# A change to a kernel

A Trainium2 kernel in raw Bass. Each change is traced through the code before it is run; then its result is given, and at the end why.

## The inputs

From the reference program:

~~~python
D_MODEL = 1024
BATCH = 1
SEQ = 128
DEPTH = 2
DEC_BATCH = 1
DEC_SEQ = 256
PAST_LEN = 128
GRID_W = 64
GDN_HEADS = 4
GDN_DK = 128
GDN_DV = 128
GDN_W = GDN_HEADS * GDN_DV
SHORT_CONV = 5
GDN_CHUNK = 64
GLA_HEADS = 4
GLA_DK = 64
GLA_DV = 128
GLA_KW = GLA_HEADS * GLA_DK
GLA_VW = GLA_HEADS * GLA_DV
GLA_RANK = 16
GLA_TAU = 16.0
GLA_CHUNK = 64
DIFF_HEADS = 4
DIFF_DH = 64
DIFF_VD = 2 * DIFF_DH
DIFF_QW = DIFF_HEADS * 2 * DIFF_DH
DIFF_VW = DIFF_HEADS * DIFF_VD
Q_BLOCK = 128
ROPE_THETA = 10000.0
MIX_W = 512
N_BRANCH = 3
N_EXPERTS = 16
N_GROUPS = 4
GROUP_SIZE = N_EXPERTS // N_GROUPS
TOP_K = 2
D_FF = 512
ALPHA = (2 * DEPTH) ** 0.25
BETA_INIT = (8 * DEPTH) ** -0.25
EPS = 1e-6
IN_SIZES = (3 * GDN_W, GDN_W, 2 * GDN_HEADS, 2 * GDN_HEADS,
            GLA_KW, GLA_KW, GLA_VW, GLA_VW, 2 * GLA_RANK,
            DIFF_QW, DIFF_QW, DIFF_VW, N_BRANCH * D_MODEL)
IN_SPLITS = tuple(sum(IN_SIZES[:i + 1]) for i in range(len(IN_SIZES) - 1))
D_IN = sum(IN_SIZES)
~~~

The reference program's inputs, by name, type and shape:

~~~text
x_prompt: float32 [1, 128, 1024]
x_sample: float32 [1, 256, 1024]
c: float32 [1, 1024]
state_gdn: float32 [1, 2, 2, 4, 128, 128]
state_gla: float32 [1, 2, 2, 4, 64, 128]
cache_k: float32 [1, 2, 128, 4, 128]
cache_v: float32 [1, 2, 128, 4, 128]
c_ctx: float32 [1024]
w_mod: float32 [2, 1024, 6144]
b_mod: float32 [2, 6144]
w_in: float32 [2, 1024, 8240]
gdn_conv: float32 [2, 5, 1536]
gdn_a_log: float32 [2, 2, 4]
gdn_dt_bias: float32 [2, 2, 4]
gdn_norm: float32 [2, 128]
gla_w_gate: float32 [2, 2, 16, 256]
gla_b_gate: float32 [2, 2, 256]
gla_norm: float32 [2, 128]
diff_lambda: float32 [2, 4, 64]
diff_norm: float32 [2, 128]
w_branch: float32 [2, 3, 512, 1024]
w_out: float32 [2, 1024, 1024]
ln_g: float32 [2, 2, 1024]
ln_b: float32 [2, 2, 1024]
router_w: float32 [1024, 16]
router_b: float32 [16]
exp_w_gate: float32 [2, 16, 1024, 512]
exp_w_up: float32 [2, 16, 1024, 512]
exp_w_down: float32 [2, 16, 512, 1024]
~~~

## The kernel

This version passes the check below. Parts that the changes do not touch are left out, as marked.

~~~python
from contextlib import ExitStack
import concourse.bass as bass
import numpy as np
from concourse import mybir
F32 = mybir.dt.float32
U32 = mybir.dt.uint32
ALU = mybir.AluOpType
ACT = mybir.ActivationFunctionType
AX = mybir.AxisListType
P = 128
D = 1024
KC = D // P
DEPTH = 2
SEQ, DEC = 128, 256
T = (SEQ + DEC) // P
TOK = T * P
H = 4
W5 = 512
GLA_DK = 64
HALF = 64
# ... lines 21 to 25 left out
E = 16
NG = 4
ALPHA = (2 * DEPTH) ** 0.25
EPS = 1e-6
TAU = 16.0
DIR = 2
LEVELS = 7
CW = TOK + 2
# ... lines 34 to 40 stand in the diff
    return 0.8 - 0.6 * float(np.exp(-0.3 * l))
def constants():
    k, i = np.arange(P)[:, None], np.arange(P)[None, :]
    same = (k // HALF) == (i // HALF)
    mats = dict(ident=k == i, tri0=k <= i, tri1=k >= i, ones=np.ones((P, P)))
# ... lines 46 to 49 left out
    base = i // HALF * HALF
    for d in range(DIR):
        upto = lambda t: same & ((k <= t) if d == 0 else (k >= t))
        ref = base + (HALF // 2 if d == 0 else HALF // 2 - 1)
        mats[f"sum{d}"] = upto(i)
# ... lines 55 to 60 stand in the diff
    cols["sel"] = sel
    e, f = np.arange(4)[:, None], np.arange(4)[None, :]
    cols["before"] = np.broadcast_to((f < e).astype(np.float32).reshape(1, 16), (P, 16))
    pos = np.arange(DEC)
    inv = np.float32(10000.0) ** (-np.arange(0, 32, 2, dtype=np.float32) / np.float32(32))
    rot = np.zeros((DEC, 2, 2, 2, 16), np.float32)
    for half, where in enumerate((pos // 64, pos % 64)):
# ... lines 68 to 71 left out
    at, where = 0, {}
# ... lines 73 to 75 left out
    return np.ascontiguousarray(np.concatenate(list(cols.values()), axis=1), np.float32), where
# ... lines 77 to 88 left out
def program(nc, a, consts, y_prompt, y_sample, new_gdn, new_gla, new_k, new_v):
    order = weight_stream()
    place = {key: n for n, key in enumerate(order)}
    _, cwhere = constants()
    with ExitStack() as ctx:
        def sb(name, width, parts=P):
            return ctx.enter_context(nc.sbuf_tensor(name, [parts, width], F32))
        sems = {}
        def sem(name):
            if name not in sems:
                sems[name] = ctx.enter_context(nc.semaphore(name))
            return sems[name]
        cst = sb("cst", sum(w for _, w in cwhere.values()))
        x = sb("x", T * D)
        xt = sb("xt", KC * TOK)
# ... lines 104 to 110 stand in the diff
        rbias = sb("rbias", E)
        wsmall = sb("wsmall", DEPTH * KC * 48)
        convrow = sb("convrow", DEPTH * P, 12 * TAPS)
        convc = sb("convc", 12 * TAPS)
# ... lines 115 to 125 stand in the diff
        tail = shared[:, 10752:13312]
        lnp, mtmp = tail[:, 0:2 * D], tail[:, 2 * D:]
        mrow = late[:, T * D:T * D + 2 * W5]
        ckv = tail[:, 0:2 * W5]
        u_gdn = shared[:, 6144:13312]
        u_gla = shared[:, 0:6144]
        u_att = proj
        banks = [ctx.enter_context(nc.psum_tensor(f"bank{b}", [P, W5], F32)) for b in range(8)]
        bank_full = [sem(f"bank{b}_full") for b in range(8)]
        bank_free = [sem(f"bank{b}_free") for b in range(8)]
        slot_in = [sem(f"slot{s}_in") for s in range(RING)]
        def c(name, a0=None, a1=None):
            at, w = cwhere[name]
            return cst[:, at + (a0 or 0):at + (w if a1 is None else a1)]
        def fan(ap, n):
            return ap.unsqueeze(1).broadcast_to([ap.shape[0], n, ap.shape[-1]])
        def wide(ap, w):
            return ap.unsqueeze(2).broadcast_to([ap.shape[0], ap.shape[1], w])
        xv = x[:, :].rearrange("p (t d) -> p t d", t=T)
        xtv = xt[:, :].rearrange("p (k t) -> p k t", k=KC)
# ... lines 146 to 154 left out
        yacc = proj[:, T * D:].rearrange("p (t d) -> p t d", t=T)
        ktok = late[:, 0:T * W5].rearrange("p (t w) -> p t w", t=T)
        vtok = late[:, T * W5:2 * T * W5].rearrange("p (t w) -> p t w", t=T)
        dqv = late[:, 0:T * W5].rearrange("p (t w) -> p t w", t=T)
        dkv = late[:, T * W5:2 * T * W5].rearrange("p (t w) -> p t w", t=T)
        dvv = late[:, 2 * T * W5:].rearrange("p (t w) -> p t w", t=T)
        mg = late[:, 0:T * D].rearrange("p (t d) -> p t d", t=T)
        ov = otok[:, :].rearrange("p (t w) -> p t w", t=T)
        ring_in = [ring[:, s * CHUNK_W:(s + 1) * CHUNK_W].rearrange("p (k n) -> p k n", k=KC) for s in range(RING)]
# ... lines 164 to 175 stand in the diff
        chunk_end = {}
        def take(pe, key):
            b = turn[0] % 8
            turn[0] += 1
# ... lines 180 to 199 stand in the diff
            at = (d * len(GD) + GD[name]) * W5
            return u_gdn[:, at:at + W5] if h is None else u_gdn[:, at + h * P:at + (h + 1) * P]
        def square(m):
# ... lines 203 to 226 left out
        def dp(s):
            return u_att[:, 3584 + s * KEYS:3584 + (s + 1) * KEYS]
        def dw(i):
# ... lines 230 to 235 stand in the diff
            act.wait_ge(sem("conv_done"), l * 12 + m + 1)
            act.activation(qk[:, m, 0:CW], conv_out(m), ACT.Silu).then_inc(sem("silu_done"), 1)
        def gate_in(act, name, l, v):
# ... lines 239 to 244 stand in the diff
        def branch_ot(act, l, br):
            for h in range(H):
                ps, free = full(act, ("ot", l, br, h))
                act.activation(ot[:, br * 4 + h, :], ps[:, 0:TOK], ACT.Copy).then_inc(free, 1)
        block = ctx.enter_context(nc.Block())
        def batch(l, p, d):
# ... lines 251 to 256 stand in the diff
            pe.transpose(ps[:, 0:16], crow[0:16, :], c("ident")[0:16, 0:16]).then_inc(ready, 1)
            drained(pe, "cond")
            scv = scol[:, :].rearrange("p (c k) -> p k c", c=2)
            def tokens_product(key, l, w_of, width=W5, scale_key=None):
                for t in range(T):
                    ps, ready = take(pe, (key, l, t))
# ... lines 263 to 266 left out
            def transpose_x(l, which):
# ... lines 268 to 278 left out
                drained(pe, ("xt", l, which, KC - 1))
# ... lines 280 to 286 left out
            def modulation(l, first):
                for j in range(first, first + 7):
                    if j < first + 6:
                        ps, ready = take(pe, ("mod", l, j))
                        slot = arrived(pe, ("mod", l, j))
# ... lines 292 to 312 left out
            for l in range(DEPTH):
# ... lines 314 to 318 left out
                for m in range(12):
                    ps, ready = take(pe, ("qkv", l, m))
                    slot = arrived(pe, ("qkv", l, m // 4))
# ... lines 322 to 337 left out
                for name in ("z",):
                    slot = arrived(pe, (name, l, 0))
# ... lines 340 to 516 left out
                for name in ("dq", "dk", "dv"):
                    slot = arrived(pe, (name, l, 0))
# ... lines 519 to 567 left out
                for s in range(3):
                    for half in range(2):
                        slot = arrived(pe, ("merge", l, 2 * s + half))
                        tokens_product(("mergel", 2 * s + half), l, lambda k: ring_in[slot][:, k, :])
                        chunk_end["merge", l, 2 * s + half] = (("mergel", 2 * s + half), l, T - 1)
                    slot = arrived(pe, ("branch", l, s))
# ... lines 574 to 583 left out
                for k in range(KC):
                    ps, ready = take(pe, ("mixt", l, k))
                    if k == 0:
                        drained(pe, ("branch", l, 2, T - 1, 1))
                        pe.wait_ge(sem("mixed"), l + 1)
# ... lines 589 to 591 left out
                drained(pe, ("mixt", l, KC - 1))
                for half in range(2):
                    slot = arrived(pe, ("out", l, half))
# ... lines 595 to 598 left out
                ps, ready = take(pe, ("router", l))
                pe.wait_ge(sem("router_in"), 32)
                for t in range(T):
                    for k in range(KC):
# ... lines 603 to 642 stand in the diff
            sp.dma_start(cst[:, :], consts).then_inc(sem("consts_in"), 16)
            sp.dma_start(crow[0:8, :], a["c_ctx"].rearrange("(k p) -> k p", p=P)).then_inc(sem("cond_in"), 16)
            sp.dma_start(crow[8:16, :], a["c"].rearrange("b (k p) -> (b k) p", p=P)).then_inc(sem("cond_in"), 16)
            sp.dma_start(xv[:, 0, :], a["x_prompt"][0]).then_inc(sem("x_in"), 16)
            sp.dma_start(xv[:, 1:3, :], a["x_sample"][0].rearrange("(t p) d -> p t d", p=P)).then_inc(sem("x_in"), 16)
            rows = lambda w: w.rearrange("(k p) n -> p k n", p=P)
            source = {
# ... lines 650 to 660 left out
            def load(key, e=None):
                name, l, j = key
                slot = place[key] % RING
                dst = (ring_dn if name in ("branch", "down") else ring_in)[slot]
                sp.dma_start(dst, source[name](l, j if e is None else e)).then_inc(slot_in[slot], 16)
            def reusable(key):
                n = place[key] - RING
                if n < 0:
# ... lines 669 to 676 stand in the diff
                for key in order[place["mod", l, 0]:place["gate", l, 0]]:
                    if key[0] == "mod":
                        j = key[2]
                        if l or j > 1:
                            drained(sp, ("mod", l, j - 2) if j > 1 else ("mod", l - 1, 10 + j))
                        sp.dma_start(brow[0:2, j % 2 * W5:(j % 2 + 1) * W5],
                                     a["b_mod"][l, j * W5:(j + 1) * W5].partition_broadcast(2))\
                            .then_inc(sem(f"bias_row{j % 2}_in"), 16)
                    reusable(key)
                    load(key)
# ... lines 687 to 696 stand in the diff
            def link(ins):
                steps[0] += 1
                ins.then_inc(sem("pool_steps"), 1)
                pool.wait_ge(sem("pool_steps"), steps[0])
            for l in range(DEPTH):
                pin = sem(f"params{l}_in")
# ... lines 703 to 724 left out
            link(pool.memset(s_gla[:, :], 0.0))
            pool.wait_ge(sem("gate_w_in"), 64)
            link(pool.memset(small[:, 1000:1001], 0.0))
            pool.memset(small[:, 1001:1002], 0.0).then_inc(sem("fixed_set"), 1)
            for l in range(DEPTH):
                if l:
                    pool.wait_ge(sem("mixed"), l)
                for at in (0, 130, 388):
                    ins = pool.memset(qk[:, :, at:at + 2], 0.0)
                    if at == 388:
                        ins.then_inc(sem("pads"), 1)
                def ln_params(which):
                    if which:
# ... lines 738 to 740 left out
                    for i, name in enumerate(("ln_g", "ln_b")):
                        pool.dma_start(lnp[:, i * D:(i + 1) * D], a[name][l, which].partition_broadcast(P)).then_inc(sem("ln_in"), 16)
# ... lines 743 to 765 left out
                for p, tiles in enumerate(PAIRS):
                    for d, t in enumerate(tiles):
# ... lines 768 to 778 left out
                        pool.tensor_tensor(gd(d, "m").rearrange("p (h i) -> p h i", h=H), fan(c("ident"), H),
                                           wide(col(BETA + t * 8 + d * 4, 4), P), ALU.mult).then_inc(sem("gdn_rows"), 1)
# ... lines 781 to 796 left out
                for d in range(DIR):
                    for hh in range(2):
                        if l:
                            full(pool, ("gla_inter", l - 1, 2, d, 1))
                        rows_ = slice(hh * 64, hh * 64 + 64)
# ... lines 802 to 811 left out
                for d in range(DIR):
                    drained(pool, ("gla_ds", l, 0, d, 1))
                    for hh in range(2):
                        rows_ = slice(hh * 64, hh * 64 + 64)
# ... lines 816 to 834 left out
        def _(act):
            steps = [0]
            def link(ins):
                steps[0] += 1
                ins.then_inc(sem("act_steps"), 1)
                act.wait_ge(sem("act_steps"), steps[0])
# ... lines 841 to 853 left out
            for l in range(DEPTH):
# ... lines 855 to 859 left out
                            act.wait_ge(sem("mixed"), l)
# ... lines 861 to 923 left out
                for p in range(3):
# ... lines 925 to 939 left out
                    for hh in range(2):
                        ins = act.activation(gl_qz[hh * 64:hh * 64 + 64, hh * W5:(hh + 1) * W5], ps[hh * 64:hh * 64 + 64, :], ACT.Copy)
# ... lines 942 to 953 left out
                act.activation(col(LAM, 2), col(LAM, 2), ACT.Exp).then_inc(sem("lam_exp"), 1)
                for t in range(T + 1):
                    ps, free = full(act, ("kt", l, t))
                    act.activation(dk_all[:, :, t * P:(t + 1) * P], ps[:, :].rearrange("p (h i) -> p h i", h=H), ACT.Copy).then_inc(free, 1)
                for t in range(T):
# ... lines 959 to 963 left out
                    for s in range(2):
                        ins = act.activation(u_att[s * 64:s * 64 + 64, s * W5:(s + 1) * W5], ps[s * 64:s * 64 + 64, :], ACT.Copy)
                    ins.then_inc(free, 1)
                    nk = P if t == 0 else KEYS
                    for hh in range(H + 1):
                        if hh < H:
                            n = (l * T + t) * H + hh
                            for s in range(2):
                                ps, free = full(act, ("sc", l, t, hh, s))
                                act.wait_ge(sem("neg_max"), 2 * n + s + 1)
                                act.activation(dp(s)[:, 0:nk], ps[:, 0:nk], ACT.Exp, bias=col(NM + s, 1), scale=DH ** -0.5,
                                               accum_out=col(SUMP + s, 1)).then_inc(free, 1)
                        if hh:
# ... lines 977 to 981 left out
                            act.activation(dwt(n % 2)[:, 0:nk], ps[:, 0:nk], ACT.Copy).then_inc(free, 1)
                branch_root(act, l, 2)
                branch_ot(act, l, 2)
                for s in range(3):
                    for half in range(2):
                        for t in range(T):
# ... lines 988 to 992 left out
                            act.activation(mg[:, t, half * W5:(half + 1) * W5], ps[:, :], ACT.Sigmoid).then_inc(free, 1)
                for k in range(KC):
                    ps, free = full(act, ("mixt", l, k))
                    act.activation(xtv[:, k, :], ps[:, 0:TOK], ACT.Copy).then_inc(free, 1)
                root(RS, T, "ln", l * 2 + 1)
# ... lines 998 to 1007 stand in the diff
            steps = [0]
            def link(ins):
                steps[0] += 1
                ins.then_inc(sem("dve_steps"), 1)
                dve.wait_ge(sem("dve_steps"), steps[0])
            def layer_norm(l, which):
                n = l * 2 + which
                for t in range(T):
                    for half in range(2):
                        ins = dve.bn_stats(col(ST + half * 6, 6), xv[:, t, half * W5:(half + 1) * W5])
                        link(ins)
                    link(dve.bn_aggr(col(MV + 2 * t, 2), col(ST, 12)))
                    ins = dve.tensor_scalar(col(RS + t, 1), col(MV + 2 * t + 1, 1), EPS, None, ALU.add)
                    if t < T - 1:
                        link(ins)
                ins.then_inc(sem("ln_var"), 1)
# ... lines 1024 to 1030 left out
                for t in range(T):
                    dve.tensor_tensor(xv[:, t, :], xv[:, t, :], lnp[:, D:2 * D], ALU.add).then_inc(sem("x_ready"), 1)
            def modulate(l, which):
                shift, scale = (0, 8) if which == 0 else (24, 32)
                for k in range(KC):
# ... lines 1036 to 1038 left out
                    dve.tensor_scalar(xtv[:, k, SEQ:], ps[:, SEQ:TOK], modv[:, scale + k, 1:2], modv[:, shift + k, 1:2],
                                      ALU.mult, ALU.add).then_inc(free, 1)
            def finish(l, br):
# ... lines 1042 to 1045 left out
                dve.tensor_scalar(col(SS, 12), col(SS, 12), 1.0 / P, EPS, ALU.mult, ALU.add).then_inc(sem("branch_var"), 1)
# ... lines 1047 to 1056 left out
            def mod_out(l, i):
# ... lines 1058 to 1060 left out
                dst = modt[:, i * 8:(i + 1) * 8]
# ... lines 1062 to 1078 left out
            for l in range(DEPTH):
# ... lines 1080 to 1085 left out
                for m in range(12):
# ... lines 1087 to 1091 left out
                    for k in range(1, TAPS):
                        ins = dve.scalar_tensor_tensor(out=tmp, in0=qk[:, m, k:k + CW], scalar=convc[:, 12 * k + m:12 * k + m + 1],
# ... lines 1094 to 1107 left out
                for m in range(8):
                    if m < 4:
                        ins = dve.scalar_tensor_tensor(out=qk[:, m, 0:CW], in0=qk[:, m, 0:CW], scalar=P ** -0.5, in1=qnorm(m),
                                                       op0=ALU.mult, op1=ALU.mult)
                    else:
                        ins = dve.tensor_tensor(qk[:, m, 0:CW], qk[:, m, 0:CW], qnorm(m), ALU.mult)
# ... lines 1114 to 1219 left out
                for p, tiles in enumerate(PAIRS):
# ... lines 1221 to 1241 left out
                    for step in range(2):
                        for d, t in enumerate(tiles):
# ... lines 1244 to 1254 left out
                            for hp in range(2):
                                for hh in range(2):
                                    rr, cc = slice(hh * 64, hh * 64 + 64), slice(hp * 256 + hh * P, hp * 256 + hh * P + P)
                                    g0 = (d * 2 + hp) * 2 + ch
                                    ins = dve.scalar_tensor_tensor(out=s[rr, cc], in0=s[rr, cc], scalar=gla_gt(p)[rr, g0:g0 + 1],
# ... lines 1260 to 1317 left out
                for s in range(3):
                    for t in range(T):
                        for half in range(2):
# ... lines 1321 to 1323 left out
                            if s == 0:
                                dve.tensor_tensor(mix[:, t, cut], mg[:, t, cut], ps[:, :], ALU.mult).then_inc(free, 1)
                                drained(dve, ("branch", l, s, t, half))
                            else:
                                dve.tensor_tensor(tmp, mg[:, t, cut], ps[:, :], ALU.mult).then_inc(free, 1)
                                drained(dve, ("branch", l, s, t, half))
                                ins = dve.tensor_tensor(mix[:, t, cut], mix[:, t, cut], tmp, ALU.add)
                                if s == 2 and t == T - 1 and half == 1:
                                    ins.then_inc(sem("mixed"), 1)
                                else:
                                    link(ins)
                for half in range(2):
                    for t in range(T):
# ... lines 1337 to 1339 left out
                        drained(dve, (("outl", half), l, t))
# ... lines 1341 to 1345 left out
                sc, bi, cm, eq, rk, gs, gr = (RTR + at for at in (0, 48, 96, 288, 480, 528, 540))
# ... lines 1347 to 1359 left out
                    link(dve.tensor_tensor(b3, b3, fan(c("before"), n), ALU.mult))
# ... lines 1361 to 1364 left out
                link(dve.tensor_tensor(col(bi, 48), col(bi, 48), col(rk, 48), ALU.mult))
                link(dve.tensor_reduce(col(gs, 12), col(bi, 48).rearrange("p (g f) -> p g f", f=4), AX.X, ALU.add))
                ranks(gs, T, gr)
                link(dve.tensor_scalar(col(gr, 12), col(gr, 12), 0.5, None, ALU.is_lt))
                link(dve.tensor_tensor(col(sc, 48), col(sc, 48), col(rk, 48), ALU.mult))
                link(dve.tensor_tensor(col(sc, 48).rearrange("p (g f) -> p g f", f=4), col(sc, 48).rearrange("p (g f) -> p g f", f=4),
# ... lines 1371 to 1396 stand in the diff
_INS = ["x_prompt", "x_sample", "c", "state_gdn", "state_gla", "cache_k", "cache_v", "c_ctx", "w_mod", "b_mod", "w_in",
        "gdn_conv", "gdn_a_log", "gdn_dt_bias", "gdn_norm", "gla_w_gate", "gla_b_gate", "gla_norm", "diff_lambda",
        "diff_norm", "w_branch", "w_out", "ln_g", "ln_b", "router_w", "router_b", "exp_w_gate", "exp_w_up", "exp_w_down"]
_OUTS = [("y_prompt", (1, SEQ, D)), ("y_sample", (1, DEC, D)), ("new_gdn", (1, DEPTH, 2, H, P, P)),
# ... lines 1401 to 1414 left out
~~~

## The check

Each version is built for the chip and then run in the instruction-level simulator with its race detector on. The run must end, and the outputs must be finite and agree with the reference within bounds. A version can fail by a data race, a semaphore race, a deadlock, NaN or inf, wrong values, a read of memory that it has not written, or a refusal by the build. The simulator fills memory that was never written with NaN and refuses most reads of bytes that still belong to an earlier tile. The race detector takes semaphore waits and drains, with what follows from them, as order. Queue order serves between TensorE's matmuls and transposes, except in the row-tile case below; on another engine it does not order a compute instruction's write after an earlier compute instruction's read, whatever the distance. It also counts as data races, when nothing orders them, two engines on one PSUM bank and 32-partition quadrant, reads included; two matmuls from different row tiles of one tiling mode into one bank and quadrant; and two Pool instructions in which different Q7 cores both read or both write the same 16 partitions, the cores being counted from each operand's start partition. A wait on an engine's compute instruction covers its earlier compute instructions. Most reads of SBUF or PSUM bytes last written under another tensor's name are refused, padding included.

## Change 1, to the kernel above

~~~diff
--- before.py
+++ after.py
@@ -34,7 +34,10 @@
 COL = (0, SEQ + 2, SEQ + 2 + P)
 IN_COL = dict(qkv=0, z=1536, ba=2048, gqk=2064, gv=2576, r=3088, lr=3600, dq=3632, dk=4144, dv=4656, merge=5168)
 RING = 3
-LOOP_BANKS = 7
+SLOTS = 64
+MORE = TOK * 2 // SLOTS
+LOOP_BANKS = 6
+EP = E + 2
 CHUNK_W = KC * W5
 PAIRS = ((0, 0), (1, 2), (2, 1))
 def lam_init(l):
@@ -55,6 +58,8 @@
         mats[f"rel{d}"] = upto(i).astype(float) - upto(ref).astype(float)
         mats[f"tail{d}"] = same.astype(float) - upto(i).astype(float)
     cols = {n: np.asarray(m, np.float32) for n, m in mats.items()}
+    cols["before_token"] = (k < i).astype(np.float32)
+    cols["slots"] = np.broadcast_to(np.arange(TOK, dtype=np.float32)[None, :], (P, TOK))
     cols["chunks"] = (k // HALF == np.arange(2)[None, :]).astype(np.float32)
     sel = np.zeros((P, 2 * P), np.float32)
     sel[0, :P], sel[1, P:] = 1.0, 1.0
@@ -104,7 +109,6 @@
         ring = sb("ring", RING * CHUNK_W)
         gate = sb("gate", 2 * D)
         modt = sb("modt", 48 * 2)
-        brow = sb("brow", 2 * W5)
         crow = sb("crow", P, 16)
         scol = sb("scol", 16)
         router = sb("router", KC * E)
@@ -115,11 +119,12 @@
         par = sb("par", DEPTH * 656)
         wgate = sb("wgate", DEPTH * W5, 33)
         lrt = sb("lrt", TOK, 33)
-        small = sb("small", 1100)
+        small = sb("small", 1062 + 408)
         s_gdn = sb("s_gdn", DIR * W5)
         s_gla = sb("s_gla", 2 * DIR * W5)
         qkvp = sb("qkvp", 12 * 390)
         otok = sb("otok", T * W5)
+        brow = otok[:, 0:2 * W5]
         shared = sb("shared", 13312)
         late = shared[:, 0:4608]
         proj = shared[:, 4608:10752]
@@ -164,12 +169,22 @@
         ring_dn = [ring[:, s * CHUNK_W:(s + 1) * CHUNK_W].rearrange("p (m n) -> p m n", m=4) for s in range(RING)]
         smv = wsmall[:, :].rearrange("p (l k n) -> p l k n", l=DEPTH, k=KC)
         rtv = router[:, :].rearrange("p (k e) -> p k e", k=KC)
-        ag = late[:, 0:4 * TOK].rearrange("p (m t) -> p m t", m=4)
-        hact = late[:, 4 * TOK:8 * TOK].rearrange("p (m t) -> p m t", m=4)
+        htok = proj[:, 0:T * D].rearrange("p (t d) -> p t d", t=T)
+        hot = late[:, 0:384].rearrange("p (t u s) -> p t u s", t=T, u=2)
+        hotg = late[:, 384:768].rearrange("p (t u s) -> p t u s", t=T, u=2)
+        xg = [late[:, 768 + v * W5:1280 + v * W5] for v in range(2)]
+        ag = [late[:, 1792 + v * 256:2048 + v * 256] for v in range(2)]
+        hact = [late[:, 2304 + v * 256:2560 + v * 256] for v in range(2)]
+        oe, hott = late[:, 2816:3840], late[:, 3840:4224]
+        m_hot = qkvp[:, 0:192].rearrange("p (t s) -> p t s", t=T)
+        m_hotg = qkvp[:, 192:384].rearrange("p (t s) -> p t s", t=T)
+        m_xg, m_ag, m_hact = qkvp[:, 384:896], qkvp[:, 896:1152], qkvp[:, 1152:1408]
+        m_oe, m_hott = qkvp[:, 1408:2432], qkvp[:, 2432:2816]
+        jobs = ctx.enter_context(nc.sbuf_tensor("jobs", [1, 32], mybir.dt.int32))
         def col(at, n):
             return small[:, at:at + n]
         BETA, GG, GC, TOTC, EGC, ETOT, ETAIL, BEGC = (24 * n for n in range(8))
-        AB, EXPA, LAM, LPROD, SS, RS, NM, SUMP, RP, ST, MV, RTR = 192, 216, 224, 228, 360, 376, 392, 396, 400, 404, 428, 440
+        AB, EXPA, LAM, LPROD, SS, RS, NM, SUMP, RP, ST, MV, RTR, JOB = 192, 216, 224, 228, 360, 376, 392, 396, 400, 404, 428, 440, 1062
         filled = [0] * 8
         fills = {}
         turn = [0]
@@ -180,20 +195,19 @@
             if filled[b]:
                 pe.wait_ge(bank_free[b], filled[b])
             filled[b] += 1
-            fills[key] = (b, filled[b])
+            fills[key] = (b, filled[b], 0)
             return banks[b], bank_full[b]
-        def value(n, e, step):
-            return n if e is None else e * step + n
         def full(eng, key, e=None):
-            b, n = fills[key]
-            eng.wait_ge(bank_full[b], value(n, e, 2))
+            b, n, turn_ = fills[key]
+            eng.wait_ge(bank_full[b], n if e is None else e * turn_ + n)
             return banks[b], bank_free[b]
-        def drained(eng, key, e=None):
-            b, n = fills[key]
-            eng.wait_ge(bank_free[b], value(n, e, 2))
+        def drained(eng, key, e=None, back=0):
+            b, n, turn_ = fills[key]
+            eng.wait_ge(bank_free[b], n - back * turn_ if e is None else e * turn_ + (n - back * turn_))
         def arrived(eng, key, e=None):
             n = place[key]
-            eng.wait_ge(slot_in[n % RING], value(16 * (n // RING + 1), e, 16))
+            first = 16 * (n // RING + 1)
+            eng.wait_ge(slot_in[n % RING], first if e is None else e * 32 + first)
             return n % RING
         GD = dict(dt=0, a=1, lt=2, m=3, x=4, xt=5, y=6)
         def gd(d, name, h=None):
@@ -230,6 +244,20 @@
             return u_att[:, 4352 + i * KEYS:4352 + (i + 1) * KEYS]
         def dwt(i):
             return u_att[:, 5120 + i * KEYS:5120 + (i + 1) * KEYS]
+        MORE_FILLS = 6
+        more_full = [sem(f"more{b}_full") for b in range(2)]
+        more_free = [sem(f"more{b}_free") for b in range(2)]
+        MORE_KEYS = ["xg", "hott", "gate", "up", "down0", "down1"] + [(t, half) for t in range(T) for half in range(2)]
+        def more_at(key):
+            k = MORE_KEYS.index(key)
+            return k % 2, k // 2 + 1
+        def more_filled(eng, key, n):
+            b, use = more_at(key)
+            eng.wait_ge(more_full[b], n * MORE_FILLS + (MORE_FILLS + use))
+            return banks[LOOP_BANKS + b], more_free[b]
+        def more_drained(eng, key, n):
+            b, use = more_at(key)
+            eng.wait_ge(more_free[b], n * MORE_FILLS + (MORE_FILLS + use))
         def level_count(l, p, d, v):
             return ((l * 3 + p) * LEVELS + v) * DIR + d + 1
         def silu(act, l, m):
@@ -239,6 +267,7 @@
             for t in range(T):
                 ps, free = full(act, (name, l, t))
                 act.activation(v[:, t, :], ps[:, :], ACT.Silu).then_inc(free, 1)
+        chosen = col(RTR + 480, 48)
         def branch_root(act, l, br):
             act.wait_ge(sem("branch_var"), l * 3 + br + 1)
             act.activation(col(SS, 12), col(SS, 12), ACT.Sqrt).then_inc(sem("branch_std"), 1)
@@ -251,6 +280,9 @@
             return (l * 3 + p) * 2 + d
         @block.tensor
         def _(pe):
+            for b in range(2):
+                pe.sem_inc(more_full[b], MORE_FILLS)
+                pe.sem_inc(more_free[b], MORE_FILLS)
             pe.wait_ge(sem("consts_in"), 16)
             pe.wait_ge(sem("cond_in"), 32)
             ps, ready = take(pe, "cond")
@@ -603,40 +635,128 @@
                         mm = pe.matmul(ps[:, t * E:(t + 1) * E], xtv[:, k, t * P:(t + 1) * P], rtv[:, k, :],
                                        start=(k == 0), stop=(k == KC - 1))
                 mm.then_inc(ready, 1)
+                for t in range(T):
+                    for half in range(2):
+                        ps, ready = take(pe, ("htok", l, t, half))
+                        for k in range(4):
+                            mm = pe.transpose(ps[:, k * P:(k + 1) * P], xtv[:, half * 4 + k, t * P:(t + 1) * P], c("ident"))
+                        mm.then_inc(ready, 1)
+                drained(pe, ("htok", l, T - 1, 1))
+                ps, ready = take(pe, ("places", l))
+                pe.wait_ge(sem("chosen"), l + 1)
+                for t in range(T):
+                    for t2 in range(t + 1):
+                        pe.matmul(ps[:, t * E:(t + 1) * E], c("before_token" if t2 == t else "ones"),
+                                  chosen[:, t2 * E:(t2 + 1) * E], start=(t2 == 0), stop=(t2 == t))
+                for t in range(T):
+                    mm = pe.matmul(ps[:, T * E:(T + 1) * E], c("ones"), chosen[:, t * E:(t + 1) * E],
+                                   start=(t == 0), stop=(t == T - 1))
+                mm.then_inc(ready, 1)
+                def gather(ps, choice):
+                    for k in range(KC):
+                        for t in range(T):
+                            mm = pe.matmul(ps[:, k * SLOTS:(k + 1) * SLOTS], htok[:, t, k * P:(k + 1) * P], choice(t),
+                                           start=(t == 0), stop=(t == T - 1))
+                    return mm
+                def hidden(ps, slot, tokens_):
+                    for m in range(4):
+                        for k in range(KC):
+                            mm = pe.matmul(ps[:, m * SLOTS:(m + 1) * SLOTS], ring_in[slot][:, k, m * P:(m + 1) * P],
+                                           tokens_[:, k * SLOTS:(k + 1) * SLOTS], start=(k == 0), stop=(k == KC - 1))
+                    return mm
+                def down(ps, rows_, slot, half, act_):
+                    for m in range(4):
+                        mm = pe.matmul(ps[rows_, :], act_[:, m * SLOTS:(m + 1) * SLOTS],
+                                       ring_dn[slot][:, m, half * W5:(half + 1) * W5], start=(m == 0), stop=(m == 3))
+                    return mm
                 base = list(filled)
-                names = [("gatep", l, m) for m in range(4)] + [("upp", l, m) for m in range(4)]
-                names += [("downp", l, t, half) for t in range(T) for half in range(2)]
+                names = [("xg", l, 0), ("xg", l, 1), ("hott", l), ("gatep", l, 0), ("upp", l, 0), ("downp", l, 0, 0), ("downp", l, 0, 1),
+                         ("gatep", l, 1), ("upp", l, 1), ("downp", l, 1, 0), ("downp", l, 1, 1)]
+                names += [("back", l, t, half) for t in range(T) for half in range(2)]
                 for i, key in enumerate(names):
                     b = i % LOOP_BANKS
-                    fills[key] = (b, base[b] + i // LOOP_BANKS + 1)
-                for name, last in (("gate", names[3]), ("up", names[7]), ("down", names[13])):
-                    chunk_end[name, l, 0] = last
-                with pe.Fori(0, E) as e:
+                    fills[key] = (b, base[b] + i // LOOP_BANKS + 1, -(-(len(names) - b) // LOOP_BANKS))
+                for v in range(2):
+                    chunk_end["gate", l, v], chunk_end["up", l, v] = ("gatep", l, v), ("upp", l, v)
+                    chunk_end["down", l, v] = ("downp", l, v, 1)
+                with pe.Fori(0, E // 2) as i:
                     def open_bank(key):
-                        b, n = fills[key]
-                        pe.wait_ge(bank_free[b], e * 2 + (n - 1))
+                        b, n, turn_ = fills[key]
+                        pe.wait_ge(bank_free[b], i * turn_ + (n - 1))
                         return banks[b], bank_full[b]
-                    for name, fill in (("gate", "gatep"), ("up", "upp")):
-                        slot = arrived(pe, (name, l, 0), e)
-                        for m in range(4):
-                            ps, ready = open_bank((fill, l, m))
-                            for k in range(KC):
-                                mm = pe.matmul(ps[:, 0:TOK], ring_in[slot][:, k, m * P:(m + 1) * P], xtv[:, k, :],
-                                               start=(k == 0), stop=(k == KC - 1))
-                            mm.then_inc(ready, 1)
-                    slot = arrived(pe, ("down", l, 0), e)
-                    for m in range(4):
-                        drained(pe, ("upp", l, m), e)
+                    for v in range(2):
+                        ps, ready = open_bank(("xg", l, v))
+                        if v == 0:
+                            pe.wait_ge(sem("choices"), i + (l * (E // 2 + 1) + 1))
+                        gather(ps, lambda t: hot[:, t, v, :]).then_inc(ready, 1)
+                    ps, ready = open_bank(("hott", l))
+                    for t in range(T):
+                        mm = pe.transpose(ps[:, t * P:(t + 1) * P], hotg[:, t, :, :].rearrange("p u s -> p (u s)"), c("ident"))
+                    mm.then_inc(ready, 1)
+                    for v in range(2):
+                        drained(pe, ("xg", l, v), i)
+                        for name, fill in (("gate", "gatep"), ("up", "upp")):
+                            slot = arrived(pe, (name, l, v), i)
+                            ps, ready = open_bank((fill, l, v))
+                            hidden(ps, slot, xg[v]).then_inc(ready, 1)
+                        slot = arrived(pe, ("down", l, v), i)
+                        drained(pe, ("upp", l, v), i)
+                        for half in range(2):
+                            ps, ready = open_bank(("downp", l, v, half))
+                            down(ps, slice(v * SLOTS, (v + 1) * SLOTS), slot, half, hact[v]).then_inc(ready, 1)
+                    drained(pe, ("hott", l), i)
+                    for v in range(2):
+                        for half in range(2):
+                            drained(pe, ("downp", l, v, half), i)
                     for t in range(T):
                         for half in range(2):
-                            ps, ready = open_bank(("downp", l, t, half))
-                            for m in range(4):
-                                mm = pe.matmul(ps[:, :], hact[:, m, t * P:(t + 1) * P],
-                                               ring_dn[slot][:, m, half * W5:(half + 1) * W5],
-                                               start=(m == 0), stop=(m == 3))
-                            mm.then_inc(ready, 1)
+                            ps, ready = open_bank(("back", l, t, half))
+                            pe.matmul(ps[:, :], hott[:, t * P:(t + 1) * P], oe[:, half * W5:(half + 1) * W5],
+                                      start=True, stop=True).then_inc(ready, 1)
                 for b in range(LOOP_BANKS):
-                    filled[b] += 2 * E
+                    filled[b] += E // 2 * -(-(len(names) - b) // LOOP_BANKS)
+                for b in (LOOP_BANKS, LOOP_BANKS + 1):
+                    pe.wait_ge(bank_free[b], filled[b])
+                pe.wait_ge(sem("jobs_listed"), l + 1)
+                count = pe.value_load(jobs[0:1, 30:31], min_val=0, max_val=MORE)
+                with pe.If(count > 0):
+                    before = pe.value_load(jobs[0:1, 31:32], min_val=0, max_val=MORE)
+                    with pe.Fori(0, count) as j:
+                        n = before + j
+                        def more_bank(key):
+                            b, use = more_at(key)
+                            pe.wait_ge(more_free[b], n * MORE_FILLS + (MORE_FILLS + use - 1))
+                            return banks[LOOP_BANKS + b], more_full[b]
+                        def more_arrived(s):
+                            pe.wait_ge(sem(f"more_chunk{s}_in"), n * 16 + 16)
+                            return (place["gate", l, 0] + s) % RING
+                        pe.wait_ge(sem("more_choices"), n + 1)
+                        ps, ready = more_bank("xg")
+                        ps2, ready2 = more_bank("hott")
+                        gather(ps, lambda t: m_hot[:, t, :]).then_inc(ready, 1)
+                        for t in range(T):
+                            mm = pe.transpose(ps2[0:SLOTS, t * P:(t + 1) * P], m_hotg[:, t, :], c("ident"))
+                        mm.then_inc(ready2, 1)
+                        more_drained(pe, "xg", n)
+                        for s, name in enumerate(("gate", "up")):
+                            slot = more_arrived(s)
+                            ps, ready = more_bank(name)
+                            hidden(ps, slot, m_xg).then_inc(ready, 1)
+                        slot = more_arrived(2)
+                        more_drained(pe, "up", n)
+                        for half in range(2):
+                            ps, ready = more_bank(f"down{half}")
+                            down(ps, slice(0, SLOTS), slot, half, m_hact).then_inc(ready, 1)
+                        for key in ("hott", "down0", "down1"):
+                            more_drained(pe, key, n)
+                        for t in range(T):
+                            for half in range(2):
+                                ps, ready = more_bank((t, half))
+                                pe.matmul(ps[:, :], m_hott[0:SLOTS, t * P:(t + 1) * P], m_oe[0:SLOTS, half * W5:(half + 1) * W5],
+                                          start=True, stop=True).then_inc(ready, 1)
+                        for half in range(2):
+                            more_drained(pe, (T - 1, half), n)
+                pe.sem_inc(sem("experts_done"), 1)
                 turn[0] = 0
         @block.sync
         def _(sp):
@@ -669,8 +789,8 @@
                     return
                 name, l, j = order[n]
                 if name in ("gate", "up", "down"):
-                    b, first = fills[chunk_end[name, l, 0]]
-                    sp.wait_ge(bank_full[b], first + 2 * (E - 1))
+                    b, first, turn_ = fills[chunk_end[name, l, j % 2]]
+                    sp.wait_ge(bank_full[b], first + turn_ * (E // 2 - 1))
                 else:
                     full(sp, chunk_end[order[n]])
             for l in range(DEPTH):
@@ -687,10 +807,30 @@
                 for name in ("gate", "up", "down"):
                     reusable((name, l, 0))
                     load((name, l, 0))
-                with sp.Fori(0, E - 1) as e:
-                    for name in ("gate", "up", "down"):
-                        full(sp, chunk_end[name, l, 0], e)
-                        load((name, l, 0), e + 1)
+                with sp.Fori(0, E // 2 - 1) as i:
+                    for v in range(2):
+                        for name in ("gate", "up", "down"):
+                            full(sp, chunk_end[name, l, v], i)
+                            load((name, l, v), i * 2 + (v + 1))
+                for name in ("gate", "up", "down"):
+                    reusable((name, l, E - 1))
+                    load((name, l, E - 1))
+                for name in ("gate", "up", "down"):
+                    b, first, turn_ = fills[chunk_end[name, l, 1]]
+                    sp.wait_ge(bank_full[b], first + turn_ * (E // 2 - 1))
+                sp.wait_ge(sem("jobs_listed"), l + 1)
+                count = sp.value_load(jobs[0:1, 30:31], min_val=0, max_val=MORE)
+                with sp.If(count > 0):
+                    before = sp.value_load(jobs[0:1, 31:32], min_val=0, max_val=MORE)
+                    with sp.Fori(0, count) as j:
+                        e = sp.value_load(jobs[0:1, bass.ds(j, 1)], min_val=0, max_val=E - 1)
+                        for s, (name, key) in enumerate((("gate", "gate"), ("up", "up"), ("down", "down1"))):
+                            b, use = more_at(key)
+                            sp.wait_ge(more_full[b], (before + j) * MORE_FILLS + use)
+                            slot = (place["gate", l, 0] + s) % RING
+                            dst = (ring_dn if name == "down" else ring_in)[slot]
+                            sp.dma_start(dst, source[name](l, e)).then_inc(sem(f"more_chunk{s}_in"), 16)
+                sp.wait_ge(sem("experts_done"), l + 1)
         @block.gpsimd
         def _(pool):
             steps = [0]
@@ -998,10 +1138,38 @@
                 gates_out(l, 1)
                 ps, free = full(act, ("router", l))
                 act.activation(col(RTR, 48), ps[:, 0:48], ACT.Sigmoid).then_inc(free, 1)
-                with act.Fori(0, E) as e:
-                    for m in range(4):
-                        ps, free = full(act, ("gatep", l, m), e)
-                        act.activation(ag[:, m, :], ps[:, 0:TOK], ACT.Silu).then_inc(free, 1)
+                for t in range(T):
+                    for half in range(2):
+                        ps, free = full(act, ("htok", l, t, half))
+                        act.activation(htok[:, t, half * W5:(half + 1) * W5], ps[:, :], ACT.Copy).then_inc(free, 1)
+                with act.Fori(0, E // 2) as i:
+                    for v in range(2):
+                        ps, free = full(act, ("xg", l, v), i)
+                        act.activation(xg[v], ps[:, :], ACT.Copy).then_inc(free, 1)
+                    ps, free = full(act, ("hott", l), i)
+                    act.activation(hott, ps[:, 0:TOK], ACT.Copy).then_inc(free, 1)
+                    for v in range(2):
+                        rows_ = slice(v * SLOTS, (v + 1) * SLOTS)
+                        ps, free = full(act, ("gatep", l, v), i)
+                        act.activation(ag[v], ps[:, 0:256], ACT.Silu).then_inc(free, 1)
+                        for half in range(2):
+                            ps, free = full(act, ("downp", l, v, half), i)
+                            act.activation(oe[rows_, half * W5:(half + 1) * W5], ps[rows_, :], ACT.Copy).then_inc(free, 1)
+                act.wait_ge(sem("jobs_listed"), l + 1)
+                count = act.value_load(jobs[0:1, 30:31], min_val=0, max_val=MORE)
+                with act.If(count > 0):
+                    before = act.value_load(jobs[0:1, 31:32], min_val=0, max_val=MORE)
+                    with act.Fori(0, count) as j:
+                        n = before + j
+                        ps, free = more_filled(act, "xg", n)
+                        act.activation(m_xg, ps[:, :], ACT.Copy).then_inc(free, 1)
+                        ps, free = more_filled(act, "hott", n)
+                        act.activation(m_hott[0:SLOTS, :], ps[0:SLOTS, 0:TOK], ACT.Copy).then_inc(free, 1)
+                        ps, free = more_filled(act, "gate", n)
+                        act.activation(m_ag, ps[:, 0:256], ACT.Silu).then_inc(free, 1)
+                        for half in range(2):
+                            ps, free = more_filled(act, f"down{half}", n)
+                            act.activation(m_oe[0:SLOTS, half * W5:(half + 1) * W5], ps[0:SLOTS, :], ACT.Copy).then_inc(free, 1)
                 root(RS, T, "ln", l * 2 + 2)
         @block.vector
         def _(dve):
@@ -1371,26 +1539,96 @@
                                        wide(col(gr, 12), 4), ALU.mult))
                 link(dve.tensor_reduce(col(RS, T), col(sc, 48).rearrange("p (t e) -> p t e", t=T), AX.X, ALU.add))
                 link(dve.reciprocal(col(RS, T), col(RS, T)))
-                link(dve.tensor_tensor(col(sc, 48).rearrange("p (t e) -> p t e", t=T), col(sc, 48).rearrange("p (t e) -> p t e", t=T),
-                                       wide(col(RS, T), E), ALU.mult))
-                link(dve.memset(proj[:, T * D:2 * T * D], 0.0))
-                gates3 = col(sc, 48).rearrange("p (t e) -> p t e", t=T)
-                with dve.Fori(0, E) as e:
-                    for m in range(4):
-                        drained(dve, ("gatep", l, m), e)
-                        ps, free = full(dve, ("upp", l, m), e)
-                        dve.tensor_tensor(hact[:, m, :], ag[:, m, :], ps[:, 0:TOK], ALU.mult).then_inc(free, 1)
+                gates = col(cm, T * EP).rearrange("p (t e) -> p t e", t=T)
+                places = col(cm + T * EP, T * EP).rearrange("p (t e) -> p t e", t=T)
+                link(dve.memset(col(cm, T * EP), 0.0))
+                link(dve.memset(col(cm + T * EP, T * EP), -1.0))
+                link(dve.tensor_tensor(gates[:, :, 0:E], col(sc, 48).rearrange("p (t e) -> p t e", t=T), wide(col(RS, T), E), ALU.mult))
+                dve.tensor_scalar(chosen, col(sc, 48), 0.0, None, ALU.is_gt).then_inc(sem("chosen"), 1)
+                dve.memset(proj[:, T * D:2 * T * D], 0.0)
+                ps, free = full(dve, ("places", l))
+                dve.wait_ge(sem("chosen"), l + 1)
+                link(dve.scalar_tensor_tensor(out=col(bi, 48), in0=ps[:, 0:48], scalar=1.0, in1=chosen, op0=ALU.add, op1=ALU.mult))
+                link(dve.tensor_scalar(places[:, :, 0:E], col(bi, 48).rearrange("p (t e) -> p t e", t=T), -1.0, None, ALU.add))
+                num, mor, inc = (small[0:1, RTR + at:RTR + at + E] for at in (0, 16, 32))
+                dve.tensor_copy(num, ps[0:1, 48:64]).then_inc(free, 1)
+                drained(dve, ("places", l))
+                link(dve.tensor_scalar(mor, num, float(SLOTS), None, ALU.is_gt))
+                for s in range(2, TOK // SLOTS):
+                    link(dve.scalar_tensor_tensor(out=mor, in0=num, scalar=float(SLOTS * s), in1=mor, op0=ALU.is_gt, op1=ALU.add))
+                link(dve.tensor_tensor_scan(inc, c("ones")[0:1, 0:E], mor, 0.0, ALU.mult, ALU.add))
+                ja, jb = (small[0:1, at:at + MORE * E].rearrange("p (j e) -> p j e", j=MORE) for at in (JOB, JOB + 192))
+                idx = c("slots")[0:1, 0:MORE]
+                link(dve.tensor_tensor(ja, fan(inc, MORE), wide(idx, E), ALU.is_le))
+                link(dve.tensor_tensor(jb, ja, fan(mor, MORE), ALU.mult))
+                je, jc = small[0:1, JOB + 384:JOB + 396], small[0:1, JOB + 396:JOB + 408]
+                link(dve.tensor_reduce(je, ja, AX.X, ALU.add))
+                link(dve.tensor_scalar(je, je, float(E - 1), None, ALU.min))
+                link(dve.tensor_reduce(jc, jb, AX.X, ALU.add))
+                link(dve.tensor_tensor(jc, idx, jc, ALU.subtract))
+                link(dve.tensor_scalar(jc, jc, 1.0, float(SLOTS), ALU.add, ALU.mult))
+                link(dve.tensor_scalar(jc, jc, float(TOK - SLOTS), 0.0, ALU.min, ALU.max))
+                total = small[0:1, 1060:1061]
+                if l == 0:
+                    link(dve.memset(total, 0.0))
+                else:
+                    dve.wait_ge(sem("experts_done"), l)
+                link(dve.tensor_copy(jobs[0:1, 0:MORE], je))
+                link(dve.tensor_copy(jobs[0:1, MORE:2 * MORE], jc))
+                link(dve.tensor_copy(jobs[0:1, 31:32], total))
+                dve.tensor_copy(jobs[0:1, 30:31], inc[:, E - 1:E]).then_inc(sem("jobs_listed"), 1)
+                link(dve.tensor_tensor(total, total, inc[:, E - 1:E], ALU.add))
+                def choices(i):
+                    for v in range(2):
+                        ins = dve.tensor_tensor(hot[:, :, v, :], fan(c("slots", 0, SLOTS), T),
+                                                places[:, :, bass.ds(i * 2 + v, 1)].broadcast_to([P, T, SLOTS]), ALU.is_equal)
+                    ins.then_inc(sem("hot"), 1)
+                    dve.wait_ge(sem("hot"), i + (l * (E // 2 + 1) + 1))
+                    for v in range(2):
+                        ins = dve.tensor_tensor(hotg[:, :, v, :], hot[:, :, v, :],
+                                                gates[:, :, bass.ds(i * 2 + v, 1)].broadcast_to([P, T, SLOTS]), ALU.mult)
+                    ins.then_inc(sem("choices"), 1)
+                choices(0)
+                with dve.Fori(0, E // 2) as i:
+                    for v in range(2):
+                        drained(dve, ("gatep", l, v), i)
+                        ps, free = full(dve, ("upp", l, v), i)
+                        dve.tensor_tensor(hact[v], ag[v], ps[:, 0:256], ALU.mult).then_inc(free, 1)
+                    full(dve, ("hott", l), i)
+                    choices(i + 1)
                     for t in range(T):
                         for half in range(2):
                             ycut = yacc[:, t, half * W5:(half + 1) * W5]
-                            b, n = fills["downp", l, t, half]
-                            dve.wait_ge(bank_free[b], e * 2 + (n - 2))
-                            ps, free = full(dve, ("downp", l, t, half), e)
-                            dve.scalar_tensor_tensor(out=ycut, in0=ps[:, :], scalar=gates3[:, t, bass.ds(e, 1)],
-                                                     in1=ycut, op0=ALU.mult, op1=ALU.add).then_inc(free, 1)
-                for t in range(T):
-                    b, n = fills["downp", l, t, 1]
-                    dve.wait_ge(bank_free[b], n + 2 * (E - 1))
+                            drained(dve, ("back", l, t, half), i, back=1)
+                            ps, free = full(dve, ("back", l, t, half), i)
+                            dve.tensor_tensor(ycut, ycut, ps[:, :], ALU.add).then_inc(free, 1)
+                for t in range(T):
+                    for half in range(2):
+                        drained(dve, ("back", l, t, half), back=1 - E // 2)
+                count = dve.value_load(jobs[0:1, 30:31], min_val=0, max_val=MORE)
+                with dve.If(count > 0):
+                    before = dve.value_load(jobs[0:1, 31:32], min_val=0, max_val=MORE)
+                    with dve.Fori(0, count) as j:
+                        n = before + j
+                        e = dve.value_load(jobs[0:1, bass.ds(j, 1)], min_val=0, max_val=E - 1)
+                        first = dve.value_load(jobs[0:1, bass.ds(j + MORE, 1)], min_val=0, max_val=TOK - SLOTS)
+                        dve.tensor_tensor(m_hot, fan(c("slots")[:, bass.ds(first, SLOTS)], T),
+                                          places[:, :, bass.ds(e, 1)].broadcast_to([P, T, SLOTS]), ALU.is_equal)\
+                            .then_inc(sem("more_hot"), 1)
+                        dve.wait_ge(sem("more_hot"), n + 1)
+                        dve.tensor_tensor(m_hotg, m_hot, gates[:, :, bass.ds(e, 1)].broadcast_to([P, T, SLOTS]), ALU.mult)\
+                            .then_inc(sem("more_choices"), 1)
+                        more_drained(dve, "gate", n)
+                        ps, free = more_filled(dve, "up", n)
+                        dve.tensor_tensor(m_hact, m_ag, ps[:, 0:256], ALU.mult).then_inc(free, 1)
+                        for t in range(T):
+                            for half in range(2):
+                                ycut = yacc[:, t, half * W5:(half + 1) * W5]
+                                ps, free = more_filled(dve, (t, half), n)
+                                dve.tensor_tensor(ycut, ycut, ps[:, :], ALU.add).then_inc(free, 1)
+                        for half in range(2):
+                            more_drained(dve, (T - 1, half), n)
+                for t in range(T):
                     link(dve.tensor_tensor(yacc[:, t, :], yacc[:, t, :], gatev[:, min(t, 1), :], ALU.mult))
                     link(dve.scalar_tensor_tensor(out=xv[:, t, :], in0=xv[:, t, :], scalar=ALPHA, in1=yacc[:, t, :], op0=ALU.mult, op1=ALU.add))
                 layer_norm(l, 1)
~~~

### Trace

1. The diff, in order.
 - Constants: LOOP_BANKS 7 to 6, SLOTS=64, MORE=384*2//64=12, EP=18.
 - New constant columns `before_token` (128) and `slots` (384).
 - `brow` loses its own tensor and becomes `otok[:, 0:1024]`; `small` grows to 1470.
 - Expert buffers: `htok` in `proj`; `hot`, `hotg`, `xg`, `ag`, `hact`, `oe`, `hott` in `late`; `m_*` in `qkvp[:, 0:2816]`; a new int32 `jobs`.
 - Helpers: `fills` triples, `back`, `e * 32`; `more_full`/`more_free` pairs on banks 6 and 7.
 - PE: token transposes, `places`, a loop of 8 expert pairs, a conditional job loop, `experts_done`.
 - SP: paired loads, the last expert, job loads, a wait on `experts_done`.
 - ACT: copies and Silu for both loops. DVE: places, job list, choices, accumulation.
 - The printed diff has no hunk inside the Pool block.

2. Space. Added words per partition: 512 + 370 + 32 = 914; removed: 1024. The total shrinks. `late` use ends at 4224 of 4608, `m_hott` at 2816 of 4680. This closes.

3. Loop banks. 17 names over 6 banks give turns 3,3,3,3,3,2. xg0 b0, xg1 b1, hott b2, gate0 b3, up0 b4, down00 b5, down01 b0, gate1 b1, up1 b2, down10 b3, down11 b4, then back on b5,b0,b1,b2,b3,b4. `open_bank` waits `i * turn_ + (n - 1)`. On bank 0 at i=0 with base f the waits are f, f+1, f+2; at i=4, f+12 to f+14; at i=7, f+21 to f+23. Then `filled` grows by 24, which matches 8*3. This closes; no cycle appears, since each bank's previous user is drained by ACT or DVE before PE's next need.

4. Weights. Gate of expert 0 waits 16*(n//3+1); v=1 has a place three later, so 16 more; pair i adds 32. SP loads experts 1 to 14 in seven trips, then expert 15 after `reusable`, whose chunk is expert 14's (v=0, trip 7): `first + turn_ * 7`. Sixteen loads per slot. This closes.

5. Choices. Per layer 9 calls. PE waits `i + (l*9 + 1)`: 1 for i=0, 8 for i=7, 10 at the start of layer 1. May `choices(i + 1)` overwrite `hot` while PE still reads it? `full(dve, ("hott", l), i)` waits on a PE instruction after both gathers, and that covers them. The last call uses i=8, indices 16 and 17, inside EP=18, where gates are 0 and places -1. This closes.

6. Pair buffers. `xg`, `ag`, `hact`, `hott` and `oe` are rewritten only after a fill that PE issues after the reads of the previous trip; for `ag`, PE passes `drained(pe, ("upp", l, v), i)` first. Two halves of `oe` are filled at partitions 0-63 and 64-127, and both drains precede the back matmuls. Accumulation uses `back=1`, so the previous add on that tile has finished. This closes.

7. Job list. Are `jobs` bytes read before being written? Entries 0 to 11, 12 to 23, 30 and 31 are written before or by the copy that increments `jobs_listed`; DVE's own read follows a `link` on a later instruction. In layer 1 the rewrite waits `experts_done`. Offsets clip at 384-64=320. This closes.

8. Job banks. Each semaphore starts at 6 from `pe.sem_inc`. Job n's use u needs `n*6 + 6 + u - 1` free; keys alternate banks, six each. SP's wait `n*6 + use` means the previous job's fill. Banks 6 and 7 are first drained of older fills through `bank_free`. This closes.

9. `brow` in `otok`. Could a bias DMA hit `otok` while a branch still uses it? For layer 1, SP waits `experts_done` at the end of layer 0. For the second half of the modulation, the place in the stream (`weight_stream`) is left out, so nothing is held against it.

10. `qkvp` as the home of `m_*`. Its other users include `qk`, 12 blocks of 390 columns. The only Pool writer printed is `for at in (0, 130, 388): ins = pool.memset(qk[:, :, at:at + 2], 0.0)`, preceded by `if l: pool.wait_ge(sem("mixed"), l)`. Is layer 1's memset ordered after layer 0's job loop?

11. `mixed` reaches 1 at DVE's `mix` add for s=2, t=2, half=1 in layer 0, before the output projection, router and experts. The job loop then writes `m_hot` (columns 0-191), `m_hotg` (192-383), `m_xg` (384-895) and so on to 2816. Pads of block 0 lie at 0-1, 130-131, 388-389; those of block 1 at 390-391, 520-521, 778-779; blocks 2 to 6 lie inside too, and block 7 partly. So pad columns and job buffers overlap.

12. Does another Pool wait order them? Pool's printed waits late in a layer concern the GLA fills, which precede `mixed`. `ln_params(1)` has hidden waits; it fills `lnp`, needed by the layer norm after the experts, so a wait for the end of the experts is not suggested there. `experts_done` is waited on by SP and DVE only, and no added line makes Pool wait for it. The `pads` increment orders later consumers after the memset, not the memset after the jobs.

13. Timing. Once `mixed` is 1 and Pool has finished layer 0's own work, it can zero the pads while PE, ACT and DVE read and write the same bytes. If the memset comes first in time, `m_hot` leaves ones, zeros and activations in the pad columns, and layer 1's convolution reads them as padding. Either way there is no order.

14. Does the job loop run? It needs an expert with more than 64 of 384 tokens in layer 0. Assignments are 768 over 16 experts, a mean of 48, so an overflow needs a third above the mean. The selected counts are input data not printed; biased, correlated routing makes one overfull expert likely among 16. With no overflow the overlap never occurs.

15. Forecast. Semaphore counts, banks and loop buffers close. The remaining fault is the unguarded sharing of `qkvp` between layer 0's jobs and Pool's layer 1 pad memset, released by `mixed` alone. The detector would meet it before any output comparison, as a data race; wrong values are second. A pass remains possible if no expert overflows in layer 0 or a hidden Pool wait supplies the order.

Verdict before the run: it fails with a data race (chance of passing: 23 in 100).

### Result

The version failed with a data race.

~~~text
RaceCondition: Single-core race (core 0)
WRITE(qkvp) without proper synchronization with prior op WRITE(qkvp) which is Pool instruction #129, but this WRITE is only synchronized with Pool instructions through #120.
Prior Instruction I-6586 :  PL Memset wait:S[mixed]>=1 out=[dt.float32@qkvp_set:[[4680, 128], [390, 12], [1, 2]]] mode=Const constant=0 
Current Instruction I-9726 : DVE TensorTensor out=[dt.float32@qkvp_set:[[4680, 128], [1, 192]]] in=[dt.float32@cst_set:R[DVE_tmp_9731][[4114, 128], [0, 3], [1, 64]], dt.float32@small_set:R[DVE_tmp_9737][[1470, 128], [18, 3], [0, 64]]] op=AluOpType.is_equal  update:S[more_hot]++1
~~~

## Trying a fix

Step 13 found it. Pool Memset #129, waiting `S[mixed]>=1`, is layer 1's pad memset on `qk`; DVE TensorTensor I-9726, updating `more_hot`, is layer 0's `m_hot` write over `qkvp` columns 0-191, ordered only through Pool #120. Pool must wait for `experts_done`.

~~~diff
--- before.py
+++ after.py
@@ -869,5 +869,5 @@
             for l in range(DEPTH):
                 if l:
-                    pool.wait_ge(sem("mixed"), l)
+                    pool.wait_ge(sem("experts_done"), l)
                 for at in (0, 130, 388):
                     ins = pool.memset(qk[:, :, at:at + 2], 0.0)
~~~

PE raises `experts_done` after the last `more_drained`, which follows DVE's last adds and through them the ACT and PE uses of the `m_*` buffers. It also follows PE's wait on `mixed`, so the old order is kept. No count or space changes, and no layer 0 work printed needs Pool's layer 1, so a deadlock is unlikely. The main risk is a later fault, likely around `brow` in `otok`, that this race hid. Chance of passing: 77 in 100.

The patched version passed the check.

The run confirms that waiting on `experts_done` orders layer 1's pad memset after layer 0's jobs; the patched version was not run on a chip. The patch cures the fault. It gives up any overlap of Pool's layer 1 start with layer 0's router and experts, even when no job runs. The forecast's fear of a hidden fault around `brow` rested on left-out lines, and the check reported none.

## Why change 1 failed

The deciding rule is the one in the Trainium skill's overview: engines run independently unless a semaphore orders them. Before the change no job used `qkvp`, so a gate that opened at the last `mix` add was late enough. A chip would be exposed too (not run): a job may leave data in pads where layer 1's convolution needs zeros, or a memset between a job's write and its read may wipe job data.

The trace in hindsight. The forecast was right. Steps 10 to 12 decided it. Step 12's judgement of `ln_params(1)` and step 14's overfull expert were guesses; the result settles both: DVE issued a job write, and no hidden wait ordered it with the memset. The message shows step 13's first case, the memset earlier. Step 9's open doubt over `brow` in `otok` is settled for the checker, since the patched version keeps that alias and passes. Steps 4 and 9 rest on the unseen `weight_stream`. Step 13 is wrong in a detail: `m_hot` leaves only ones and zeros, and the activations come from `m_xg` and the buffers after it.

To carry over. When scratch buffers move into a tensor that another engine prepares for the next layer, check that engine's gate: a semaphore that marked the tensor's old last use may now fire before its new last use.
